# A change to a kernel

A Trainium2 kernel in raw Bass. Each change is traced through the code before it is run; then its result is given, and at the end why.

## The inputs

From the reference program:

~~~python
D_MODEL = 1024
BATCH = 1
SEQ = 512
DEPTH = 1
CHUNK = 64
QBLK = 128
ATT_HEADS = 16
ATT_HEAD_DIM = 64
ATT_WIDTH = ATT_HEADS * ATT_HEAD_DIM
POOL_WINDOWS = (2, 4, 8, 16)
POOL_GROUPS = len(POOL_WINDOWS)
POOL_WIDTH = D_MODEL
POOL_GROUP_DIM = POOL_WIDTH // POOL_GROUPS
SSM_EXPAND = 2
SSM_INNER = SSM_EXPAND * D_MODEL
SSM_HEAD_DIM = 64
SSM_HEADS = SSM_INNER // SSM_HEAD_DIM
SSM_GROUPS = 4
SSM_HEADS_PER_GROUP = SSM_HEADS // SSM_GROUPS
SSM_STATE = 128
SSM_CONV = 4
SSM_CONV_DIM = SSM_INNER + 2 * SSM_GROUPS * SSM_STATE
N_BRANCHES = 3
N_EXPERTS = 16
N_EXPERT_GROUPS = 4
EXPERTS_PER_GROUP = N_EXPERTS // N_EXPERT_GROUPS
TOP_K = 2
EXPERT_DFF = 512
MOE_BLOCK = 256
DEEPNORM_ALPHA = (2 * DEPTH) ** 0.25
DEEPNORM_BETA = (8 * DEPTH) ** -0.25
LN_EPS = 1e-5
RMS_EPS = 1e-6
IN_SPLITS = (ATT_WIDTH, ATT_WIDTH, ATT_WIDTH, ATT_HEADS, POOL_WIDTH,
             SSM_INNER, SSM_CONV_DIM, SSM_HEADS, N_BRANCHES * D_MODEL)
IN_WIDTH = sum(IN_SPLITS)
DEPTH_2 = 2
def setup_inputs(seed=0):
    out = dict(first_inputs(seed))
    for name, value in second_inputs(seed + 1).items():
        if name != "x":
            out[name + "_2"] = value
    return out
def setup_inputs(seed=0):
    import zlib
    import numpy as np
    out = dict(_drawn_inputs(seed))
    spreads = {}
    factors = {'b_forget': 44.68,
     'pool_scale': 3.384,
     'conv_b': 8.0,
     'd_skip': 6.687,
     'ssm_norm_w': 3.836,
     'b_ada': 2.943,
     'ln_ffn_b': 2.697,
     'mla_q_norm_2': 8.0,
     'mla_kv_norm_2': 8.0,
     'ssm_log_dt_2': 61.976,
     'ssm_a_re_2': 64.0,
     'ssm_a_im_2': 55.736,
     'ssm_b_re_2': 64.0,
     'ssm_b_im_2': 64.0,
     'ssm_c_re_2': 64.0,
     'ssm_c_im_2': 64.0,
     'ssm_b_glu_2': 64.0,
     'mlp_b1_2': 8.0,
     'mlp_b2_2': 6.092,
     'mod_mix_b_2': 8.0,
     'mod_ffn_b_2': 5.072,
     'ln_mix_b_2': 3.735,
     'ln_ffn_b_2': 3.889}
    for name, (base, spread) in spreads.items():
        noise = np.random.default_rng([zlib.crc32(name.encode()), seed]).standard_normal(out[name].shape)
        drawn = base * np.exp(spread * noise) if base else spread * noise
        out[name] = __import__('jax').numpy.asarray(drawn.astype(out[name].dtype))
    for name, factor in factors.items():
        out[name] = (out[name] * factor).astype(out[name].dtype)
    return out
~~~

## The kernel

This version passes the check below. Parts that the changes do not touch are left out, as marked.

~~~python
from contextlib import ExitStack, contextmanager
import math
import concourse.bass as bass
from concourse import mybir
F32 = mybir.dt.float32
I32 = mybir.dt.int32
F32R = mybir.dt.float32r
ALU = mybir.AluOpType
ACT = mybir.ActivationFunctionType
AX = mybir.AxisListType
P = 128
D = 1024
# ... lines 13 to 15 left out
STRIP = 512
FT = STRIP // P
HALF = STRIP // 2
HT = HALF // P
HEADS, HD = 16, 64
G_SSM, R_SSM, P_SSM, N_SSM = 4, 8, 64, 128
SSM_INNER = G_SSM * R_SSM * P_SSM
KG = SSM_INNER // G_SSM // P
KI = SSM_INNER // P
CONV = 4
XBC_TILES = (SSM_INNER + 2 * G_SSM * N_SSM) // P
Q0, K0, V0 = 0, D, 2 * D
F0 = 3 * D
U0 = F0 + HEADS
Z0 = U0 + D
XBC0 = Z0 + SSM_INNER
B0 = XBC0 + SSM_INNER
C0 = B0 + G_SSM * N_SSM
DT0 = XBC0 + XBC_TILES * P
GATE0 = DT0 + G_SSM * R_SSM
IN_WIDTH = GATE0 + 3 * D
POOL_WINDOWS = (2, 4, 8, 16)
PAD = max(POOL_WINDOWS)
NE, EG, DFF = 16, 4, 512
KE = DFF // P
TOP = 2
NBLK = NE + (TOP * T - NE) // P
ALPHA_1 = 2 ** 0.25
LN_EPS, RMS_EPS = 1e-5, 1e-6
MLA_HEADS, NOPE, ROPE, VD = 8, 128, 64, 128
QL, KVL = 256, 128
GC, STATE = 16, 64
S5_GROUPS = D // GC
S5_TILES = S5_GROUPS * STATE // P
DF2 = 4 * D
K2 = DF2 // P
ALPHA_2 = 4 ** 0.25
NEG = -1e30
TWO_PI = 2 * math.pi
PI_SAFE = 3.1415925
PI_A = 6.28125
PI_B = 0.0019350051879882812
PI_C = TWO_PI - PI_A - PI_B
ROUND = 12582912.0
VECTORS = [
    ("c", 8), ("b_ada", 48), ("pool_scale", 8), ("conv_b", 24), ("ssm_norm_w", 16), ("ln_mix_g", 8), ("ln_mix_b", 8),
    ("conv_w", 96), ("ln_ffn_g", 8), ("ln_ffn_b", 8), ("c_2", 8), ("mla_kv_norm_2", 1), ("mla_q_norm_2", 2),
    ("mod_mix_b_2", 48), ("mod_ffn_b_2", 48), ("ssm_a_re_2", 32),
    ("mlp_b1_2", 64), ("mlp_b2_2", 16), ("ssm_a_im_2", 32), ("ssm_d_2", 8), ("ssm_b_glu_2", 8),
    ("ln_mix_g_2", 16), ("ln_mix_b_2", 16), ("ln_ffn_g_2", 16), ("ln_ffn_b_2", 16),
]
def vector_places():
    at, places = 0, {}
    for name, rows in VECTORS:
        if at % P + rows > P:
            at += P - at % P
        places[name] = (at, rows)
        at += rows
    return places, (at + P - 1) // P
class Steps:
    def __init__(self, eng, sem, base=0):
        self.eng, self.sem, self.base, self.n = eng, sem, base, 0
    def __call__(self, ins):
        ins.then_inc(self.sem, 1)
        self.n += 1
        self.eng.wait_ge(self.sem, self.base + self.n)
    def start(self, ins):
        ins.then_inc(self.sem, 1)
        self.n += 1
        return self.n
    def after(self, n):
        self.eng.wait_ge(self.sem, self.base + n)
class Kernel:
    def __init__(self, nc, stack, ins):
        self.nc, self.stack, self.ins = nc, stack, ins
        self.finished = []
        self.ps = stack.enter_context(nc.psum_tensor("banks", [P, 8, 512], F32))
    def sb(self, name, shape, dt=F32, stack=None):
        return (stack or self.stack).enter_context(self.nc.sbuf_tensor(name, shape, dt))
    @contextmanager
# ... lines 96 to 110 stand in the diff
    k.places = places
    k.ident = k.sb("ident", [P, P])
    k.ones = k.sb("ones", [P, P])
    k.future_mask = k.sb("future_mask", [P, P])
    k.past_cap = k.sb("past_cap", [P, P])
    k.cols = k.sb("cols", [P, groups * P])
    k.eps_ln = k.sb("eps_ln", [P, 1])
    k.eps_rms = k.sb("eps_rms", [P, 1])
    k.silu_c = k.sb("silu_c", [P, 2, KD])
    k.mod = k.sb("mod", [P, 48 + 4 * 24])
    k.x = k.sb("x", [P, KD, T])
    k.neg_f = k.sb("neg_f", [HEADS, T])
    rows_of = {"conv_w": "k (j p) -> (k j) p", "ssm_a_re_2": "(j two) s -> j (two s)", "ssm_a_im_2": "(j two) s -> j (two s)"}
    with k.stage("constants", "rows_zeroed", "rows_loaded", "x_loaded", "pool_step", "consts_ready", "params_turned",
                 "params_copied", "x_turned", "x_copied", "sig_done", "vec_step") as (block, s, sb):
        rows = sb("rows", [P, groups, P])
        xt = sb("xt", [P, TB, D])
        sig = sb("sig", [P, 2, KD])
        @block.sync
        def _(sp):
            k.clear(sp)
            sp.dma_start(xt[:], k.ins["x"][0].rearrange("(b p) d -> p b d", p=P)).then_inc(s["x_loaded"], 16)
            sp.wait_ge(s["rows_zeroed"], 1)
            for name, (at, n) in places.items():
                a = k.ins[name]
                if name in ("conv_w", "ssm_a_re_2", "ssm_a_im_2"):
                    a = a[0].rearrange(rows_of[name], p=P) if name == "conv_w" else a[0].rearrange(rows_of[name], two=2)
                else:
                    a = a.rearrange("l (j p) -> (l j) p", p=P)
                sp.dma_start(rows[at % P:at % P + n, at // P, :], a).then_inc(s["rows_loaded"], 16)
        @block.gpsimd
        def _(pool):
            pool.memset(rows[:], 0.0).then_inc(s["rows_zeroed"], 1)
            pool.memset(k.ident[:], 0.0).then_inc(s["pool_step"], 1)
            pool.memset(k.ones[:], 1.0).then_inc(s["pool_step"], 1)
            pool.memset(k.future_mask[:], 0.0).then_inc(s["pool_step"], 1)
            pool.memset(k.past_cap[:], 0.0).then_inc(s["pool_step"], 1)
            pool.memset(k.eps_ln[:], LN_EPS).then_inc(s["pool_step"], 1)
            pool.memset(k.eps_rms[:], RMS_EPS).then_inc(s["pool_step"], 1)
            pool.wait_ge(s["pool_step"], 6)
            pool.affine_select(out=k.ident[:], in_=k.ident[:], compare_op=ALU.not_equal, fill=1.0, base=0,
                               pattern=[[-1, P]], channel_multiplier=1).then_inc(s["consts_ready"], 1)
            pool.affine_select(out=k.future_mask[:], in_=k.future_mask[:], compare_op=ALU.is_ge, fill=NEG, base=0,
                               pattern=[[-1, P]], channel_multiplier=1).then_inc(s["consts_ready"], 1)
            pool.affine_select(out=k.past_cap[:], in_=k.past_cap[:], compare_op=ALU.is_ge, fill=NEG, base=0,
                               pattern=[[1, P]], channel_multiplier=-1).then_inc(s["consts_ready"], 1)
        @block.tensor
        def _(pe):
            pe.wait_ge(s["consts_ready"], 3)
            pe.wait_ge(s["x_loaded"], 16)
            for c in range(KD):
                if c >= 4:
                    pe.wait_ge(s["x_copied"], c - 3)
                for b in range(TB):
                    mm = pe.transpose(ps[:, c % 4, b * P:(b + 1) * P], xt[:, b, c * P:(c + 1) * P], k.ident[:])
                mm.then_inc(s["x_turned"], 1)
            pe.wait_ge(s["rows_loaded"], 16 * len(places))
            for g in range(groups):
                mm = pe.transpose(ps[:, 4 + g // 4, (g % 4) * P:(g % 4 + 1) * P], rows[:, g, :], k.ident[:])
            mm.then_inc(s["params_turned"], 1)
        @block.scalar
        def _(act):
            for c in range(KD):
                act.wait_ge(s["x_turned"], c + 1)
                act.activation(k.x[:, c, :], ps[:, c % 4, :], ACT.Copy).then_inc(s["x_copied"], 1)
            act.wait_ge(s["params_turned"], 1)
            for g in range(0, groups, 4):
                n = min(4, groups - g) * P
                act.activation(k.cols[:, g * P:g * P + n], ps[:, 4 + g // 4, 0:n], ACT.Copy).then_inc(s["params_copied"], 1)
            act.wait_ge(s["params_copied"], (groups + 3) // 4)
            for j, name in enumerate(("c", "c_2")):
                at = places[name][0]
                act.activation(sig[:, j, :], k.cols[:, at:at + KD], ACT.Sigmoid).then_inc(s["sig_done"], 1)
        @block.vector
        def _(dve):
            dve.wait_ge(s["sig_done"], 2)
            for j, name in enumerate(("c", "c_2")):
                at = places[name][0]
                dve.tensor_tensor(k.silu_c[:, j, :], sig[:, j, :], k.cols[:, at:at + KD], ALU.mult).then_inc(s["vec_step"], 1)
    k.col = lambda name, j=0: k.cols[:, places[name][0] + j:places[name][0] + j + 1]
def strip(k, slot, kt=KD):
    return k.w[:, slot, :].rearrange("p (k n) -> p k n", k=kt)
def modulation_stage(k):
# ... lines 194 to 199 left out
    with k.stage("modulation", *names, "vec_step", "pool_step", primed=names[SLOTS:]) as (block, s, sb):
# ... lines 201 to 245 left out
        def _(act):
            done = 0
            for _, _, rounds, col, *_ in jobs:
                with act.Fori(0, rounds) as i:
                    for slot in range(SLOTS):
                        act.wait_ge(s[summed[slot]], 1 + done + i + 1)
                        act.activation(k.mod[:, bass.ds(col + (SLOTS * i + slot) * FT, FT)], ps[:, slot, 0:FT],
                                       ACT.Copy).then_inc(s[copied[slot]], 1)
# ... lines 254 to 266 left out
def norm_stage(k, name, src, dst, scale, shift):
    ps = k.ps
    with k.stage(name, "sum_done", "sq_done", "var_done", "std_done", "vec_step", "centred", "scaled", "out_done") as (block, s, sb):
# ... lines 270 to 277 left out
        def _(pe):
# ... lines 279 to 281 left out
            for c in range(KD):
                pe.wait_ge(s["sq_done"], c + 1)
# ... lines 284 to 297 left out
        def _(act):
            for c in range(KD):
                act.wait_ge(s["centred"], c + 1)
                act.activation(sq[:, c, :], xc[:, c, :], ACT.Square).then_inc(s["sq_done"], 1)
# ... lines 302 to 306 left out
def linear(k, block, s, src, pairs, x, finish, kt=KD, banks_of=None):
# ... lines 308 to 330 left out
def columns(w, first, n=STRIP):
    return w[:, bass.ds(first, n)].rearrange("(k p) n -> p k n", p=P)
class SplitProducts:
    SEMS = ("raw_loaded0", "raw_loaded1", "raw_loaded2", "raw_loaded3", "high_done", "low_done", "half_used", "x_high", "x_low")
    PRIMED = ("low_done", "half_used")
# ... lines 336 to 341 left out
    def load(self, sp, n, src, base=0):
# ... lines 343 to 347 left out
    def high(self, act, n, base=0, rounds=0):
# ... lines 349 to 354 left out
        act.activation(self.parts[:, n % 2, 0], self.raw(n), ACT.Copy).then_inc(s["high_done"], 1)
# ... lines 356 to 369 left out
class SplitLinear(SplitProducts):
# ... lines 371 to 385 left out
    def scalar(self, act, epilogue=None):
        for kk in range(KD):
            act.activation(self.x_parts[:, 0, kk], self.x[:, kk, :], ACT.Copy).then_inc(self.s["x_high"], 1)
# ... lines 389 to 443 left out
def scan_softmax(k, s, units, scores, p_tiles, pt_tiles, values, nmax, rsum, rinv):
# ... lines 445 to 499 left out
    def scalar(act, i):
# ... lines 501 to 508 left out
        def copy_turned(n):
# ... lines 510 to 513 left out
            act.activation(pt_tiles[:, n % 2, 0:(b + 1) * P], ps[:, 3 + n % 2, 0:(b + 1) * P], ACT.Copy).then_inc(s["turned_copied"], 1)
# ... lines 515 to 521 left out
def attention_stage(k, o):
    ps, w_in = k.ps, k.ins["w_in"][0]
    pairs = HEADS // 2
    with k.stage("attention", "w_loaded", "q_done", "k_done", "v_done", "qkv_copied", "f_picked", "picked_used", *SOFTMAX, primed=("exp_done", "o_copied", "qkv_copied", "scores_done", "v_done", "weighed")) as (block, s, sb):
# ... lines 526 to 565 left out
        def _(act):
            with act.Fori(0, pairs) as i:
                act.wait_ge(s["q_done"], i + 1)
                act.wait_ge(s["weighed"], 1 + len(units) * i)
                act.activation(qt[:], ps[:, 6, :], ACT.Copy, scale=HD ** -0.5).then_inc(s["qkv_copied"], 1)
                act.wait_ge(s["k_done"], i + 1)
                act.activation(kt[:], ps[:, 7, :], ACT.Copy).then_inc(s["qkv_copied"], 1)
                act.wait_ge(s["v_done"], 1 + i + 1)
                act.activation(v[:], ps[:, 6, :].rearrange("p (b n) -> p b n", b=TB), ACT.Copy).then_inc(s["qkv_copied"], 1)
                scalar(act, i)
        @block.vector
        def _(dve):
            with dve.Fori(0, pairs) as i:
                dve.wait_ge(s["scores_done"], 1 + len(units) * i)
                for hh in range(2):
                    dve.tensor_scalar(picked[:, hh, :], k.neg_f[:], k.ident[0:HEADS, bass.ds(2 * i + hh, 1)], None,
# ... lines 582 to 585 left out
                dve.tensor_copy(o[:, bass.ds(i, 1), :], ps[:, 5:6, :]).then_inc(s["o_copied"], 1)
def ssm_stage(k, ys):
# ... lines 588 to 592 left out
    with k.stage("ssm", "w_loaded", "z_loaded", "small_loaded", "dt_done", "tile_done", "tile_copied", "conv_done", "sig_done",
                 "act_done", "z_done", "z_sig", "z_gated", "zeroed", "d_loaded", "wend_in", "a_ready", "vec_step", "act_step", "acs_ready", "small_turned", "small_copied",
                 "turned", "turned_copied", "ends_done", "ends_copied", "decay_done", "xw_ready", "cb_done", "cb_copied", "state_done", "state_ready",
                 "row_done", "row_seen", "seg_ready", "seg_exp", "row_exp", "scores_ready", "y_done", "y_read", "sq_done",
                 "ms_done", "std_done", "group_done", primed=("group_done", "ms_done", "tile_done", "z_done")) as (block, s, sb):
# ... lines 598 to 624 left out
        def wcols(i, tile, j):
            at = (16 + i) if tile == 0 else (20 + i) if tile == 1 else KG * i + tile - 2
            first = convb0 if j is None else conv0 + j * XBC_TILES
            return k.cols[:, bass.ds(first + at, 1)]
# ... lines 629 to 650 left out
        def _(pe):
            with pe.Fori(0, G_SSM) as i:
# ... lines 653 to 721 left out
                for f in range(KG):
                    pe.wait_ge(s["sq_done"], KG * i + f + 1)
# ... lines 724 to 726 left out
        def _(act):
            act.wait_ge(s["small_loaded"], 32)
            act.activation(a_log[:], a_log[:], ACT.Exp).then_inc(s["a_ready"], 1)
            with act.Fori(0, G_SSM) as i:
# ... lines 731 to 734 left out
                for c in range(NC):
# ... lines 736 to 738 left out
                    act.activation(u[:, c % 2, CONV - 1:], ps[:, c, :], ACT.Copy).then_inc(s["tile_copied"], 1)
                    if c >= 1:
                        act.wait_ge(s["conv_done"], NC * i + c)
                        act.activation(sig[:, (c - 1) % 2, :], acc[:, (c - 1) % 2, :], ACT.Sigmoid).then_inc(s["sig_done"], 1)
                act.wait_ge(s["conv_done"], NC * (i + 1))
                act.activation(sig[:, (NC - 1) % 2, :], acc[:, (NC - 1) % 2, :], ACT.Sigmoid).then_inc(s["sig_done"], 1)
                act.wait_ge(s["small_turned"], i + 1)
                act.activation(small[:], ps[:, 6, 0:2 * TB * H].rearrange("p (j c h) -> p j c h", j=2, c=TB), ACT.Copy).then_inc(s["small_copied"], 1)
                act.wait_ge(s["ends_done"], i + 1)
                act.activation(ends[:], ps[:, 7, 0:TB * H].rearrange("p (c h) -> p c h", c=TB), ACT.Copy).then_inc(s["ends_copied"], 1)
# ... lines 749 to 754 left out
                for n in range(1 + TB):
                    act.wait_ge(s["turned"], (1 + TB) * i + n + 1)
                    dst = bt[:] if n == 0 else xt[:, n - 1, :].rearrange("p (b n) -> p b n", b=KG)
                    act.activation(dst, ps[:, 4 + n % 2, :].rearrange("p (b n) -> p b n", b=TB), ACT.Copy).then_inc(s["turned_copied"], 1)
                act.wait_ge(s["cb_done"], i + 1)
                act.activation(cb[:], ps[:, 6, :].rearrange("p (b n) -> p b n", b=TB), ACT.Copy).then_inc(s["cb_copied"], 1)
# ... lines 761 to 771 left out
                for f in range(KG):
# ... lines 773 to 775 left out
                    act.activation(sq[:, f % 2, :], z[:, f, :], ACT.Square).then_inc(s["sq_done"], 1)
# ... lines 777 to 779 left out
        def _(dve):
# ... lines 781 to 785 left out
            with dve.Fori(0, G_SSM) as i:
                step = Steps(dve, s["vec_step"], VEC_STEPS * i)
                dve.wait_ge(s["dt_done"], i + 1)
                step(dve.tensor_scalar(dt[:], ps[0:H, 7, :], dt_bias[:, bass.ds(i, 1)], None, ALU.add))
# ... lines 790 to 801 left out
                step(dve.tensor_scalar(t1[:], dt[:], a_log[:, bass.ds(i, 1)], -1.0, ALU.mult, ALU.mult))
# ... lines 803 to 810 left out
                def silu(c):
                    dve.wait_ge(s["sig_done"], NC * i + c + 1)
# ... lines 813 to 861 left out
                for h in range(H):
# ... lines 863 to 874 left out
                    if h % 2:
# ... lines 876 to 878 left out
                        step(dve.scalar_tensor_tensor(out=xbc[:, 2 + f, :], in0=xbc[:, 2 + f, :], scalar=d_col[:, bass.ds(KG * i + f, 1)],
# ... lines 880 to 883 left out
                for f in range(KG):
                    at = k.places["ssm_norm_w"][0] + KG * i + f
                    dve.scalar_tensor_tensor(out=ys[:, bass.ds(KG * i + f, 1), :], in0=z[:, f:f + 1, :], scalar=k.cols[:, bass.ds(at, 1)],
# ... lines 887 to 943 left out
def pool_stage(k, pooled):
    ps, w_in = k.ps, k.ins["w_in"][0]
    with k.stage("pool", "zeroed", "counted", "recip", "copied", "pooled_done", "vec_step", *LINEAR, primed=LINEAR_PRIMED) as (block, s, sb):
        u = sb("u", [P, KD, PAD + T])
        a, b = sb("a", [P, PAD + T]), sb("b", [P, PAD + T])
        count = sb("count", [P, len(POOL_WINDOWS), PAD])
# ... lines 950 to 954 left out
        def _(pool):
# ... lines 956 to 961 left out
            for g, w in enumerate(POOL_WINDOWS):
                pool.tensor_scalar(count[:, g, :], pos[:], float(w), None, ALU.min).then_inc(s["counted"], 1)
        @block.scalar
        def _(act):
            for c in range(KD):
                act.wait_ge(done[c // FT], 1 + c % FT + 1)
                act.activation(u[:, c, PAD:], ps[:, c, :], ACT.Copy).then_inc(free[c // FT], 1)
        @block.vector
        def _(dve):
            step = Steps(dve, s["vec_step"])
            dve.wait_ge(s["counted"], len(POOL_WINDOWS))
            step(dve.reciprocal(count[:], count[:]))
            for c in range(KD):
# ... lines 975 to 984 left out
                step(dve.tensor_tensor(src[:, PAD:2 * PAD], src[:, PAD:2 * PAD], count[:, g, :], ALU.mult))
# ... lines 986 to 1032 left out
def residual_stage(k, name, w, x, alpha, gate):
    ps = k.ps
    with k.stage(name, "vec_step", *SplitProducts.SEMS, primed=SplitProducts.PRIMED) as (block, s, sb):
# ... lines 1036 to 1116 left out
def dispatch_stage(k, m):
    ps = k.ps
    BIG = float(2 * NBLK * P)
    with k.stage("dispatch", "consts_ready", "pos_done", "vec_step", "h_turned", "h_copied", "h_stored", "zeros_stored",
# ... lines 1121 to 1142 left out
        def _(pool):
# ... lines 1144 to 1154 left out
            for j in range(2):
                for b in range(TB):
                    pool.indirect_dma_start(m.slot_token, bass.IndirectOffsetOnAxis(ap=m.slots[j][:, b:b + 1], axis=0),
# ... lines 1158 to 1177 left out
        def _(act):
            for n in range(2 * TB):
                act.wait_ge(s["h_turned"], n + 1)
                act.activation(ht[:, n // 2, n % 2 * 512:(n % 2 + 1) * 512], ps[:, 2 + n % 4, :], ACT.Copy).then_inc(s["h_copied"], 1)
# ... lines 1182 to 1216 left out
class Dispatch:
    def __init__(self, k, stack):
# ... lines 1219 to 1226 left out
        self.tokens_stored, self.gathered, self.y_gathered = (
            k.stack.enter_context(k.nc.semaphore(n)) for n in ("tokens_stored", "gathered", "y_gathered"))
def experts_stage(k, m):
    ps = k.ps
    w1, w3, w2 = k.ins["w_exp_gate"][0], k.ins["w_exp_up"][0], k.ins["w_exp_down"][0]
    with k.stage("experts", "index_loaded", "loaded0", "loaded1", "loaded2", "x_turned", "x_copied", "gate_done", "up_done",
                 "sig_done", "gated", "hidden_done", "hidden_turned", "hidden_copied", "down_done", "index_used", "y_copied0", "y_copied1", "y_stored", "zeroed", "x_free",
                 primed=("gate_done", "up_done", "down_done", "x_turned", "x_copied", "hidden_turned", "y_copied0",
# ... lines 1235 to 1245 left out
        def _(sp):
            k.clear(sp)
            blocks = in_use(sp)
            with sp.Fori(0, NBLK) as n, sp.If(n < blocks):
                e = sp.value_load(m.plan[0:1, bass.ds(n, 1)], min_val=0, max_val=NE - 1)
                sp.wait_ge(s["index_used"], 1 + n)
                sp.dma_start(index[:], m.slot_token[bass.ds(n * P, P), :]).then_inc(s["index_loaded"], 16)
                sp.wait_ge(s["gate_done"], 1 + n)
                sp.dma_start(strip(k, 0), w1[bass.ds(e, 1)].rearrange("e (k p) n -> p (e k) n", p=P)).then_inc(s["loaded0"], 16)
                sp.wait_ge(s["up_done"], 1 + n)
                sp.dma_start(strip(k, 1), w3[bass.ds(e, 1)].rearrange("e (k p) n -> p (e k) n", p=P)).then_inc(s["loaded1"], 16)
                sp.wait_ge(s["down_done"], 1 + 2 * n)
                sp.dma_start(strip(k, 2, KE), w2[bass.ds(e, 1)].rearrange("e (k p) n -> p (e k) n", p=P)).then_inc(s["loaded2"], 16)
        @block.gpsimd
        def _(pool):
            pool.memset(zeros[:], 0.0).then_inc(s["zeroed"], 1)
            blocks = in_use(pool)
            with pool.Fori(0, NBLK) as n, pool.If(n < blocks):
                pool.wait_ge(s["index_loaded"], 16 * (n + 1))
                pool.wait_ge(s["x_turned"], 1 + n)
                pool.sem_inc(s["x_free"], 1)
                pool.indirect_dma_start(xg[:], None, m.h_rows, bass.IndirectOffsetOnAxis(ap=index[:], axis=0)).then_inc(m.gathered, 16)
                pool.wait_ge(m.gathered, 16 * (n + 1))
                pool.sem_inc(s["index_used"], 1)
# ... lines 1270 to 1299 left out
        def _(act):
            blocks = in_use(act)
            with act.Fori(0, NBLK) as n, act.If(n < blocks):
                act.wait_ge(s["x_turned"], 1 + n + 1)
                act.wait_ge(s["up_done"], 1 + n)
                act.activation(xt[:, 0:4, :], ps[:, 0, :].rearrange("p (c n) -> p c n", c=4), ACT.Copy).then_inc(s["x_copied"], 1)
                act.wait_ge(s["gate_done"], 1 + n + 1)
                act.wait_ge(s["hidden_done"], 1 + n)
                act.activation(sig[:], ps[:, 2, :], ACT.Sigmoid).then_inc(s["sig_done"], 1)
                act.wait_ge(s["hidden_turned"], 1 + n + 1)
                act.wait_ge(s["down_done"], 1 + 2 * n)
                act.activation(ht[:], ps[:, 4, :].rearrange("p (c n) -> p c n", c=KE), ACT.Copy).then_inc(s["hidden_copied"], 1)
                act.wait_ge(s["down_done"], 1 + 2 * n + 1)
                act.wait_ge(s["y_stored"], 1 + 16 * n)
                act.activation(y[:, 0:STRIP], ps[:, 5, :], ACT.Copy).then_inc(s["y_copied0"], 1)
                act.wait_ge(s["y_copied0"], 1 + n + 1)
                act.wait_ge(s["y_copied1"], 1 + n + 1)
                act.dma_start(m.y_rows[bass.ds(n * P, P), :], y[:]).then_inc(s["y_stored"], 16)
            act.wait_ge(s["zeroed"], 1)
            with act.Fori(0, NBLK) as n, act.If(n >= blocks):
                act.dma_start(m.y_rows[bass.ds(n * P, P), :], zeros[:]).then_inc(s["y_stored"], 16)
            act.wait_ge(s["y_stored"], 1 + 16 * NBLK)
        @block.vector
        def _(dve):
            blocks = in_use(dve)
            with dve.Fori(0, NBLK) as n, dve.If(n < blocks):
# ... lines 1326 to 1328 left out
                dve.wait_ge(s["sig_done"], n + 1)
# ... lines 1330 to 1337 left out
def combine_stage(k, m, gate):
    ps = k.ps
    with k.stage("combine", "weighed", "turned", "scaled", "vec_step", "added") as (block, s, sb):
# ... lines 1341 to 1346 left out
        def _(pool):
            for b in range(TB):
                for j in range(2):
                    pool.indirect_dma_start(rows[j][:, b, :], None, m.y_rows,
                                            bass.IndirectOffsetOnAxis(ap=m.slots[j][:, b:b + 1], axis=0)).then_inc(m.y_gathered, 16)
# ... lines 1352 to 1371 left out
        def _(act):
            for c in range(KD):
# ... lines 1374 to 1376 left out
                act.activation(t[:, c % 2, :], ps[:, c, :], ACT.Copy, scale=k.mod[:, gate + c:gate + c + 1]).then_inc(s["scaled"], 1)
def output_stage(k, out):
    ps = k.ps
    with k.stage("output", "turned", "copied", "stored") as (block, s, sb):
# ... lines 1381 to 1390 left out
        def _(act):
            for n in range(2 * TB):
                act.wait_ge(s["turned"], n + 1)
                act.activation(xt[:, n // 2, n % 2 * 512:(n % 2 + 1) * 512], ps[:, n % 4, :], ACT.Copy).then_inc(s["copied"], 1)
# ... lines 1395 to 1424 left out
def latent_stage(k, cq, ckv, k_pe, cos, sin):
# ... lines 1426 to 1428 left out
    with k.stage("latent", "loaded", "freq_ready", "pos_ready", "angle_done", "vec_step", "sin_done", "proj_done", "sq_done", "ms_done",
# ... lines 1430 to 1448 left out
        def _(pe):
# ... lines 1450 to 1458 left out
            for j, (_, first, n, _) in enumerate(NORMS):
                pe.wait_ge(s["sq_done"], first + n)
# ... lines 1461 to 1464 left out
        def _(act):
# ... lines 1466 to 1468 left out
            for c in range(3):
                act.wait_ge(s["proj_done"], c + 1)
                act.activation(sq[:, c, :], ps[:, 1 + c, :], ACT.Square).then_inc(s["sq_done"], 1)
# ... lines 1472 to 1506 left out
def latent_attention_stage(k, cq, ckv, k_pe, cos, sin, o):
# ... lines 1508 to 1510 left out
    with k.stage("latent_attention", "w_loaded", "qn_done", "qp_done", "kn_done", "v_done", "copied", "q_turned", "rope_step", *SOFTMAX, primed=("copied", "exp_done", "o_copied", "scores_done", "v_done", "weighed")) as (block, s, sb):
# ... lines 1512 to 1525 left out
        def _(sp):
            k.clear(sp)
            with sp.Fori(0, MLA_HEADS) as i:
                sp.wait_ge(s["v_done"], 1 + i)
                sp.dma_start(wq[:], columns(k.ins["mla_w_qb_2"][0], i * (NOPE + ROPE), NOPE + ROPE)).then_inc(s["w_loaded"], 16)
                sp.dma_start(wkv[:], k.ins["mla_w_kvb_2"][0][:, bass.ds(i * (NOPE + VD), NOPE + VD)]).then_inc(s["w_loaded"], 16)
# ... lines 1532 to 1551 left out
        def _(act):
            with act.Fori(0, MLA_HEADS) as i:
                act.wait_ge(s["qn_done"], i + 1)
                act.wait_ge(s["weighed"], 1 + TB * i)
                act.activation(qn[:], ps[:, 6, :], ACT.Copy, scale=scale).then_inc(s["copied"], 1)
                act.wait_ge(s["kn_done"], i + 1)
                act.activation(kn[:], ps[:, 6, :], ACT.Copy).then_inc(s["copied"], 1)
                act.wait_ge(s["v_done"], 1 + i + 1)
                act.activation(v[:], ps[:, 7, :].rearrange("p (b n) -> p b n", b=TB), ACT.Copy).then_inc(s["copied"], 1)
                scalar(act, i)
        @block.vector
        def _(dve):
            with dve.Fori(0, MLA_HEADS) as i:
# ... lines 1565 to 1572 left out
                dve.tensor_copy(o[:, bass.ds(i, 1), :], ps[:, 5:6, :]).then_inc(s["o_copied"], 1)
def mlp_stage(k, name, layer, first):
# ... lines 1575 to 1581 left out
    with k.stage(name, "h_done", "consts_done", "relu_done", "squared", "hidden_high", "hidden_low", "vec_step", *SplitProducts.SEMS,
                 primed=SplitProducts.PRIMED + ("relu_done", "squared", "hidden_high", "hidden_low", "vec_step")) as (block, s, sb):
# ... lines 1584 to 1591 left out
        def _(sp):
            k.clear(sp)
            with sp.Fori(0, STEPS) as i:
                for n in range(N):
                    if n < UP:
                        src = columns(w1, i * (HK * P) + n * HALF, HALF)
                    else:
                        g, chunk = (n - UP) // 2, (n - UP) % 2
                        src = w2[bass.ds(i * (HK * P) + chunk * D, D), g * HALF:(g + 1) * HALF].rearrange("(k p) n -> p k n", p=P)
# ... lines 1601 to 1618 left out
        def _(act):
            for c in range(KD):
# ... lines 1621 to 1625 left out
                act.activation(h_parts[:, 0, c], h[:, c % 2, :], ACT.Copy).then_inc(s["x_high"], 1)
            with act.Fori(0, STEPS) as i:
                def high(n):
                    mul.high(act, n, N * i, N // 4 * i)
                def relu(n):
                    act.wait_ge(s["half_used"], 1 + N * i + n + 1)
                    for c in range(n * HT, (n + 1) * HT):
                        act.wait_ge(s["squared"], 1 + HK * i + max(c - 1, 0))
                        act.activation(r[:, c % 2, :], ps[:, bank_of(n, c % HT), :], ACT.Relu,
                                       bias=k.cols[:, bass.ds(b1 + HK * i + c, 1)]).then_inc(s["relu_done"], 1)
                def hidden_high(n):
                    if n == 0:
                        act.wait_ge(s["half_used"], 1 + N * i)
                    for c in range(n * HT, (n + 1) * HT):
                        act.wait_ge(s["squared"], 1 + HK * i + c + 1)
                        act.activation(hidden[:, 0, c], q[:, c % 2, :], ACT.Copy).then_inc(s["hidden_high"], 1)
# ... lines 1642 to 1651 left out
        def _(dve):
# ... lines 1653 to 1656 left out
            with dve.Fori(0, STEPS) as i:
# ... lines 1658 to 1667 left out
                def add(n):
                    g = (n - UP) // 2
                    dve.wait_ge(s["half_used"], 1 + N * i + n + 1)
                    for c in range(g * HT, (g + 1) * HT):
                        step(dve.tensor_scalar(h[:, c % 2, :], ps[:, bank_of(n, c % HT), :], bias2[:, bass.ds(KD * i + c, 1)],
                                               k.mod[:, gate + c:gate + c + 1], ALU.add, ALU.mult))
                        step(dve.scalar_tensor_tensor(out=k.x[:, c, :], in0=k.x[:, c, :], scalar=keep[:, bass.ds(i, 1)],
# ... lines 1675 to 1694 left out
class S5Tables:
    def __init__(self, sb):
# ... lines 1697 to 1699 left out
        self.b_t = sb("b_t", [P, 2, KD, P])
        self.c_t = sb("c_t", [P, 3, KD, P])
def s5_tables_stage(k, tab):
    ps = k.ps
    J = S5_TILES
    with k.stage("s5_tables", "loaded", "exp_done", "vec_step", "b_ready", "c_ready", "zeroed", "b_turned", "b_copied", "c_turned", "c_copied") as (block, s, sb):
# ... lines 1706 to 1731 left out
        def _(pool):
            pool.memset(b_bd[:], 0.0).then_inc(s["zeroed"], 1)
            pool.memset(tab.turn_a[:, 0, :, 0:1], 1.0).then_inc(s["zeroed"], 1)
            pool.memset(tab.turn_a[:, 1, :, 0:1], 0.0).then_inc(s["zeroed"], 1)
        @block.scalar
        def _(act):
# ... lines 1738 to 1740 left out
            act.activation(tab.mag[:], t1[:], ACT.Exp).then_inc(s["exp_done"], 1)
# ... lines 1742 to 1744 left out
            for n in range(2 * KD):
                if n % 4 == 0:
                    act.wait_ge(s["b_turned"], n // 4 + 1)
                    act.activation(tab.b_t[:, n // 8, n % 8:n % 8 + 4, :], ps[:, n // 4, :].rearrange("p (b n) -> p b n", b=4),
                                   ACT.Copy).then_inc(s["b_copied"], 1)
            for n in range(4):
# ... lines 1751 to 1753 left out
                if n < 2:
                    act.activation(tab.c_t[:, 0, at:at + 4, :], src, ACT.Copy).then_inc(s["c_copied"], 1)
                act.activation(tab.c_t[:, 1 if n < 2 else 2, at:at + 4, :], src, ACT.Copy, scale=-1.0).then_inc(s["c_copied"], 1)
        @block.tensor
        def _(pe):
            pe.wait_ge(s["b_ready"], 4)
            for n in range(2 * KD):
                mm = pe.transpose(ps[:, n // 4, n % 4 * P:(n % 4 + 1) * P],
                                  b_bd[:, n // 8, n % 8 * 4:n % 8 * 4 + 4, :].rearrange("p j c -> p (j c)"), k.ident[:])
                if n % 4 == 3:
                    mm.then_inc(s["b_turned"], 1)
            pe.wait_ge(s["c_ready"], 4)
            for n in range(2 * KD):
                mm = pe.transpose(ps[:, 4 + n // 4, n % 4 * P:(n % 4 + 1) * P], c_bd[:, n // 8, n % 8, :], k.ident[:])
                if n % 4 == 3:
                    mm.then_inc(s["c_turned"], 1)
        @block.vector
        def _(dve):
            step = Steps(dve, s["vec_step"])
            dve.wait_ge(s["exp_done"], 1)
            step(dve.tensor_tensor(angle[:], li, dt[:], ALU.mult))
            step(dve.tensor_tensor(t1[:], lr, dt[:], ALU.mult))
            reduced_angle(step, dve, rs[:], turns[:], angle[:], 0.0)
            reduced_angle(step, dve, rc[:], turns[:], angle[:], math.pi / 2)
            dve.wait_ge(s["exp_done"], 4)
            step(dve.tensor_tensor(t1[:], tab.mag[:], rc[:], ALU.mult))
            step(dve.tensor_scalar(t1[:], t1[:], -1.0, None, ALU.add))
            step(dve.tensor_tensor(t2[:], tab.mag[:], rs[:], ALU.mult))
            step(dve.tensor_tensor(c_re[:], t1[:], lr, ALU.mult))
            step(dve.tensor_tensor(turns[:], t2[:], li, ALU.mult))
            step(dve.tensor_tensor(c_re[:], c_re[:], turns[:], ALU.add))
            step(dve.tensor_tensor(c_im[:], t2[:], lr, ALU.mult))
            step(dve.tensor_tensor(turns[:], t1[:], li, ALU.mult))
            step(dve.tensor_tensor(c_im[:], c_im[:], turns[:], ALU.subtract))
            step(dve.tensor_tensor(t1[:], lr, lr, ALU.mult))
            step(dve.tensor_tensor(t2[:], li, li, ALU.mult))
            step(dve.tensor_tensor(t1[:], t1[:], t2[:], ALU.add))
            step(dve.reciprocal(t1[:], t1[:]))
            step(dve.tensor_tensor(c_re[:], c_re[:], t1[:], ALU.mult))
            step(dve.tensor_tensor(c_im[:], c_im[:], t1[:], ALU.mult))
            def over(m, n):
                return m.rearrange("p (j o) -> p j o", o=1).to_broadcast([P, J, n])
            dve.wait_ge(s["zeroed"], 3)
            for out, (a, b), op in ((0, (c_re, c_im), ALU.subtract), (1, (c_im, c_re), ALU.add)):
                step(dve.tensor_tensor(b_out[:], b_raw[:, 0], over(a[:], GC), ALU.mult))
                step(dve.tensor_tensor(b_tmp[:], b_raw[:, 1], over(b[:], GC), ALU.mult))
                for half in range(2):
                    rows = slice(half * STATE, (half + 1) * STATE)
                    dve.tensor_tensor(b_bd[rows, out, :, half * GC:(half + 1) * GC], b_out[rows], b_tmp[rows], op).then_inc(s["b_ready"], 1)
                dve.wait_ge(s["b_ready"], 2 * out + 2)
            step(dve.tensor_reduce(odd[:, 1:2], k.ident[:].rearrange("p (j two c) -> p j two c", two=2, c=GC)[:, :, 1, :], AX.XY, ALU.add))
            step(dve.tensor_scalar(odd[:, 0:1], odd[:, 1:2], -1.0, 1.0, ALU.mult, ALU.add))
            for j in range(2):
                for half in range(2):
                    dve.tensor_scalar(c_bd[:, j, :, half * STATE:(half + 1) * STATE], c_raw[:, j], odd[:, half:half + 1], None,
                                      ALU.mult).then_inc(s["c_ready"], 1)
            def times(out, n, at, a, first):
                re, im = a[:, 0, :, first:first + n], a[:, 1, :, first:first + n]
                wr, wi = (a[:, j, :, at - 1:at].to_broadcast([P, J, n]) for j in range(2))
                ore, oim = out[:, 0, :, at:at + n], out[:, 1, :, at:at + n]
                step(dve.tensor_tensor(ore, re, wr, ALU.mult))
                step(dve.tensor_tensor(tmp[:, :, 0:n], im, wi, ALU.mult))
                step(dve.tensor_tensor(ore, ore, tmp[:, :, 0:n], ALU.subtract))
                step(dve.tensor_tensor(oim, re, wi, ALU.mult))
                step(dve.tensor_tensor(tmp[:, :, 0:n], im, wr, ALU.mult))
                step(dve.tensor_tensor(oim, oim, tmp[:, :, 0:n], ALU.add))
            for j, m in enumerate((rc, rs)):
                step(dve.tensor_copy(tab.turn_b[:, j, :, 0:1], m[:].rearrange("p (j o) -> p j o", o=1)))
            n = 1
            while n < SB:
                times(tab.turn_b, n, n, tab.turn_b, 0)
                n *= 2
            for j in range(2):
                step(dve.tensor_copy(tab.turn_a[:, j, :, 1:2], tab.turn_b[:, j, :, SB - 1:SB]))
            n = 1
            while n < T // SB:
                times(tab.turn_a, n, n + 1, tab.turn_a, 1)
                n *= 2
def s5_scan_stage(k, tab, u, g):
    ps = k.ps
    NT = S5_TILES // KD
    GELU = 2 * math.sqrt(2 / math.pi)
# ... lines 1836 to 1842 stand in the diff
        w, m = sb("w", [P, 2, T]), sb("m", [P, 2, T])
        z = sb("z", [P, 2, T])
        pr = sb("pr", [P, 2, 4, T])
        y, q = sb("y", [P, T]), sb("q", [P, T])
        @block.sync
        def _(sp):
            k.clear(sp)
# ... lines 1850 to 1866 stand in the diff
                    t = [tt[:, r, :].rearrange("p (a b) -> p a b", a=A) for r in range(2)]
                    step.start(pool.tensor_tensor(c, ar, br, ALU.mult))
                    first = step.start(pool.tensor_tensor(t[0], ai, bi, ALU.mult))
                    step.start(pool.tensor_tensor(sn, ar, bi, ALU.mult))
                    second = step.start(pool.tensor_tensor(t[1], ai, br, ALU.mult))
                    step.after(first)
                    pool.tensor_tensor(c, c, t[0], ALU.subtract).then_inc(s["table_done"], 1)
                    step.after(second)
                    pool.tensor_tensor(sn, sn, t[1], ALU.add).then_inc(s["table_done"], 1)
                    pool.wait_ge(s["table_done"], 2 * (NT * i + j + 1))
                assert step.n == TABLE_STEPS * NT
        @block.tensor
        def _(pe):
            with pe.Fori(0, KD) as i:
                pe.wait_ge(s["staged"], 3 * (i + 1))
                def inputs(j):
                    if j >= 2:
                        pe.wait_ge(s["table_used"], 1 + NT * i + j - 1)
                    else:
                        pe.wait_ge(s["table_used"], 1 + NT * i)
                    rows = slice(32 * j, 32 * j + 32)
                    for r in range(2):
                        mm = pe.matmul(ps[:, 2 * (j % 2) + r, :], bk[rows, r, :], uk[rows, :], start=True, stop=True)
                    mm.then_inc(s["bu_done"], 1)
                inputs(0)
                pe.wait_ge(s["y_out"], 1 + i)
# ... lines 1893 to 1899 stand in the diff
                    mm.then_inc(s["y_done"], 1)
# ... lines 1901 to 1906 stand in the diff
                act.activation(q[:], q[:], ACT.Sigmoid, scale=GELU).then_inc(s["sig_done"], 1)
        @block.vector
        def _(dve):
            with dve.Fori(0, KD) as i:
                step = Steps(dve, s["vec_step"], VEC * i)
                for j in range(NT):
                    c, sn = turn[:, j % 2, 0, :], turn[:, j % 2, 1, :]
                    br, bi = ps[:, 2 * (j % 2), :], ps[:, 2 * (j % 2) + 1, :]
                    dve.wait_ge(s["table_done"], 2 * (NT * i + j + 1))
                    dve.wait_ge(s["bu_done"], NT * i + j + 1)
                    step.start(dve.tensor_tensor(w[:, 0, :], c, br, ALU.mult))
                    re = step.start(dve.tensor_tensor(m[:, 0, :], sn, bi, ALU.mult))
                    step.start(dve.tensor_tensor(w[:, 1, :], c, bi, ALU.mult))
                    dve.tensor_tensor(m[:, 1, :], sn, br, ALU.mult).then_inc(s["table_used"], 1)
                    step.after(re)
                    re = step.start(dve.tensor_tensor(w[:, 0, :], w[:, 0, :], m[:, 0, :], ALU.add))
                    dve.wait_ge(s["table_used"], 1 + NT * i + j + 1)
                    im = step.start(dve.tensor_tensor(w[:, 1, :], w[:, 1, :], m[:, 1, :], ALU.subtract))
                    mag = tab.mag[:, bass.ds(NT * i + j, 1)].to_broadcast([P, T])
                    step.after(re)
                    re = step.start(dve.tensor_tensor_scan(z[:, 0, :], mag, w[:, 0, :], 0.0, ALU.mult, ALU.add))
                    step.after(im)
                    im = step.start(dve.tensor_tensor_scan(z[:, 1, :], mag, w[:, 1, :], 0.0, ALU.mult, ALU.add))
                    if j >= 2:
                        dve.wait_ge(s["y_done"], NT * i + j - 1)
                    step.after(re)
                    step.start(dve.tensor_tensor(pr[:, j % 2, 0, :], c, z[:, 0, :], ALU.mult))
                    step.start(dve.tensor_tensor(pr[:, j % 2, 3, :], sn, z[:, 0, :], ALU.mult))
                    step.after(im)
                    dve.tensor_tensor(pr[:, j % 2, 1, :], sn, z[:, 1, :], ALU.mult)
                    dve.tensor_tensor(pr[:, j % 2, 2, :], c, z[:, 1, :], ALU.mult).then_inc(s["products_done"], 1)
                dve.wait_ge(s["y_done"], NT * (i + 1))
                dve.wait_ge(s["g_done"], 1 + i)
                dve.scalar_tensor_tensor(out=y[:], in0=uk[:], scalar=k.cols[:, bass.ds(k.places["ssm_d_2"][0] + i, 1)], in1=ps[:, 4, :],
                                         op0=ALU.mult, op1=ALU.add).then_inc(s["y_out"], 1)
                dve.wait_ge(s["y_out"], 1 + i + 1)
                dve.wait_ge(s["sq_done"], i + 1)
                step(dve.tensor_scalar(q[:], q[:], 0.044715, 1.0, ALU.mult, ALU.add))
                dve.tensor_tensor(q[:], q[:], y[:], ALU.mult).then_inc(s["inner_done"], 1)
                dve.wait_ge(s["sig_done"], i + 1)
                dve.tensor_tensor(g[:, bass.ds(i, 1), :], y[:].rearrange("p (o t) -> p o t", o=1), q[:].rearrange("p (o t) -> p o t", o=1),
                                  ALU.mult).then_inc(s["g_done"], 1)
                assert step.n == VEC, step.n
def project_stage(k, name, w, dst):
    ps = k.ps
    with k.stage(name, "copied", *SplitProducts.SEMS, primed=SplitProducts.PRIMED) as (block, s, sb):
        lin = SplitLinear(k, block, s, sb, w, k.h)
        @block.scalar
        def _(act):
            def copy(n):
                act.wait_ge(s["half_used"], 1 + n + 1)
                for c in range(n * HT, (n + 1) * HT):
                    act.activation(dst[:, c, :], ps[:, c, :], ACT.Copy).then_inc(s["copied"], 1)
            lin.scalar(act, copy)
        @block.vector
        def _(dve):
            lin.vector(dve)
def glu_stage(k, g, z):
    ps, w = k.ps, k.ins["ssm_w_glu_2"][0]
    with k.stage("glu", "sig_done", "gated", *SplitProducts.SEMS, primed=SplitProducts.PRIMED) as (block, s, sb):
        lin = SplitLinear(k, block, s, sb, w, g)
        sig = sb("sig", [P, 2, T])
        @block.scalar
        def _(act):
            def sigmoid(n):
                act.wait_ge(s["half_used"], 1 + n + 1)
                for c in range(n * HT, (n + 1) * HT):
                    if c >= 2:
                        act.wait_ge(s["gated"], c - 1)
                    act.activation(sig[:, c % 2, :], ps[:, c, :], ACT.Sigmoid, bias=k.col("ssm_b_glu_2", c)).then_inc(s["sig_done"], 1)
            lin.scalar(act, sigmoid)
        @block.vector
        def _(dve):
            def gated(n):
                for c in range(n * HT, (n + 1) * HT):
                    dve.wait_ge(s["sig_done"], c + 1)
                    dve.tensor_tensor(z[:, c, :], g[:, c, :], sig[:, c % 2, :], ALU.mult).then_inc(s["gated"], 1)
            lin.vector(dve, gated)
def second_block(k, dump):
    col = lambda name, layer: (lambda c: k.col(name, layer * KD + c))
    for layer in range(2):
        mix, ffn = 48 + 48 * layer, 72 + 48 * layer
        with ExitStack() as branch:
# ... lines 1990 to 1999 left out
            else:
                g = sb("g", [P, KD, T])
                with ExitStack() as scan:
                    u = k.sb("u", [P, KD, T], stack=scan)
                    project_stage(k, "s5_in", k.ins["ssm_w_in_2"][0], u)
                    tab = S5Tables(lambda n, shape: k.sb(n, shape, stack=scan))
                    s5_tables_stage(k, tab)
                    s5_scan_stage(k, tab, u, g)
# ... lines 2008 to 2087 left out
~~~

## The check

Each version is built for the chip and then run in the instruction-level simulator with its race detector on. The run must end, and the outputs must be finite and agree with the reference within bounds. A version can fail by a data race, a semaphore race, a deadlock, NaN or inf, wrong values, a read of memory that it has not written, or a refusal by the build. The simulator fills memory that was never written with NaN and refuses most reads of bytes that still belong to an earlier tile.

## Change 1, to the kernel above

~~~diff
--- before.py
+++ after.py
@@ -96,15 +96,15 @@
     def stage(self, name, *sems, primed=()):
         with ExitStack() as stack:
             s = {x: stack.enter_context(self.nc.semaphore(f"{name}_{x}")) for x in sems}
-            self.primed = [s[x] for x in primed]
+            self.primed = [(s[x], primed.count(x)) for x in dict.fromkeys(primed)]
             with self.nc.Block() as block:
                 yield block, s, lambda n, shape, dt=F32: self.sb(f"{name}_{n}", shape, dt, stack)
             self.finished = list(s.values())
     def clear(self, sp):
         for x in self.finished:
             sp.sem_clear(x)
-        for x in self.primed:
-            sp.sem_inc(x, 1)
+        for x, n in self.primed:
+            sp.sem_inc(x, n)
 def constants_stage(k):
     nc, ps = k.nc, k.ps
     places, groups = vector_places()
@@ -1836,7 +1836,7 @@
     VEC, TABLE_STEPS = NT * 9 + 1, 6
     A = T // 32
     with k.stage("s5_scan", "staged", "bu_done", "table_step", "table_done", "vec_step", "products_done", "table_used", "y_done", "y_out",
-                 "sq_done", "inner_done", "sig_done", "g_done", primed=("g_done", "table_used", "y_out")) as (block, s, sb):
+                 "sq_done", "inner_done", "sig_done", "g_done", primed=("g_done", "table_used", "y_out", "products_done", "products_done")) as (block, s, sb):
         uk, bk, ck = sb("uk", [P, T]), sb("bk", [P, 2, P]), sb("ck", [P, 3, P])
         ta, tb = sb("ta", [P, 2, A]), sb("tb", [P, 2, 32])
         turn, tt = sb("turn", [P, 2, 2, T]), sb("tt", [P, 2, T])
@@ -1850,17 +1850,12 @@
         @block.gpsimd
         def _(pool):
             with pool.Fori(0, KD) as i:
-                pool.wait_ge(s["y_out"], 1 + i)
-                pool.tensor_copy(uk[:], u[:, bass.ds(i, 1), :].rearrange("p o t -> p (o t)")).then_inc(s["staged"], 1)
-                pool.tensor_copy(bk[:], tab.b_t[:, :, bass.ds(i, 1), :].rearrange("p r o n -> p r (o n)")).then_inc(s["staged"], 1)
-                pool.tensor_copy(ck[:], tab.c_t[:, :, bass.ds(i, 1), :].rearrange("p r o n -> p r (o n)")).then_inc(s["staged"], 1)
                 step = Steps(pool, s["table_step"], TABLE_STEPS * NT * i)
                 for j in range(NT):
                     tile = bass.ds(NT * i + j, 1)
                     step(pool.tensor_copy(ta[:], tab.turn_a[:, :, tile, 0:A].rearrange("p r o a -> p r (o a)")))
                     step(pool.tensor_copy(tb[:], tab.turn_b[:, :, tile, :].rearrange("p r o b -> p r (o b)")))
-                    if j >= 2:
-                        pool.wait_ge(s["products_done"], NT * i + j - 1)
+                    pool.wait_ge(s["products_done"], 2 + NT * i + j - 1)
                     ar, ai = (ta[:, r, :].rearrange("p (a b) -> p a b", b=1).to_broadcast([P, A, 32]) for r in range(2))
                     br, bi = (tb[:, r:r + 1, :].to_broadcast([P, A, 32]) for r in range(2))
                     c, sn = (turn[:, j % 2, r, :].rearrange("p (a b) -> p a b", a=A) for r in range(2))
@@ -1893,7 +1888,7 @@
                 for j in range(NT):
                     if j + 1 < NT:
                         inputs(j + 1)
-                    pe.wait_ge(s["products_done"], NT * i + j + 1)
+                    pe.wait_ge(s["products_done"], 2 + NT * i + j + 1)
                     rows = slice(32 * j, 32 * j + 32)
                     for n, r in enumerate((0, 1, 2, 2)):
                         mm = pe.matmul(ps[rows, 4, :], ck[:, r, 32 * j:32 * j + 32], pr[:, j % 2, n, :], start=(n == 0), stop=(n == 3))
@@ -1901,6 +1896,10 @@
         @block.scalar
         def _(act):
             with act.Fori(0, KD) as i:
+                act.wait_ge(s["y_out"], 1 + i)
+                act.activation(uk[:], u[:, bass.ds(i, 1), :].rearrange("p o t -> p (o t)"), ACT.Copy).then_inc(s["staged"], 1)
+                act.activation(bk[:], tab.b_t[:, :, bass.ds(i, 1), :].rearrange("p r o n -> p r (o n)"), ACT.Copy).then_inc(s["staged"], 1)
+                act.activation(ck[:], tab.c_t[:, :, bass.ds(i, 1), :].rearrange("p r o n -> p r (o n)"), ACT.Copy).then_inc(s["staged"], 1)
                 act.wait_ge(s["y_out"], 1 + i + 1)
                 act.activation(q[:], y[:], ACT.Square).then_inc(s["sq_done"], 1)
                 act.wait_ge(s["inner_done"], i + 1)
~~~

### Trace

**Step 1. The hunks.**
- `stage`/`clear`: `self.primed` becomes pairs `(s[x], primed.count(x))`, and `clear` issues `sp.sem_inc(x, n)`. This touches every primed stage.
- `s5_scan` header: `"products_done"` is listed twice in `primed`, so its start value is 2.
- gpsimd: the `y_out` wait and the three copies into `uk`, `bk`, `ck` (three `staged` increments) go. The `products_done` wait loses `if j >= 2` and gains 2. It guards `turn[:, j % 2]`.
- tensor: the `products_done` wait before the y matmuls (bank 4, `pr`, `ck`) gains 2.
- scalar: a `y_out` wait and three `ACT.Copy` instructions into `uk`, `bk`, `ck` are added, each incrementing `staged`.

**Step 2. Priming in the other stages.** The old code issued one `sem_inc(x, 1)` per entry, and the new one issues a single increment by the entry's count. Distinct names still get 1: attention lists six different names, and mlp adds `relu_done`, `squared`, `hidden_high`, `hidden_low`, `vec_step` to `low_done`, `half_used`. Even a repeated name would reach its old total. `primed` is a tuple or a slice (`names[SLOTS:]`), both of which have `count`. The only printed reader of `self.primed` is `clear`, which now unpacks pairs. The other stages' values do not move.

**Step 3. Constants.** `S5_TILES` = 64·64/128 = 32, KD = 8, NT = 4. With m = NT·i + j, m runs 0 to 31. NT is even, so slot j % 2 equals m % 2.

**Step 4. Does the pool wait protect `turn`?** The wait is `2 + NT * i + j - 1` = m + 1 on a semaphore that starts at 2, so it asks for m − 1 real product increments.
- m=0 waits for 1 and m=1 for 2. The prime meets both, and slots 0 and 1 are untouched.
- m=2 waits for 3: one real increment, tile 0 finished. Tile 0 was the last user of slot 0.
- m=4 (i=1, j=0) waits for 5: three real, tiles 0 to 2 finished. Slot 0 last belonged to tile 2.
- m=5 waits for 6: tile 3 finished, last user of slot 1.
- m=31 waits for 32: 30 real, tiles 0 to 29.

The VectorE readers of `c`, `sn` end with the `pr[:, j % 2, 2, :]` product that carries the increment. The product just before it reads `sn` with no increment of its own. VectorE is a strict FIFO per the Trainium skill's TensorE page, and its VectorE page says the next operation normally starts only when the pipe has emptied. The m−2 hand-off is the one the passing version used for j = 2, 3. Slot reuse across the i boundary, formerly covered by `y_out`, is now covered by this count.

**Step 5. Is the prime ordered before VectorE's first increment of `products_done`?** VectorE first waits `table_done >= 2`. Pool produces that only after `wait_ge(products_done, 1)`, and before any real increment only SP's `sem_inc(x, 2)` can satisfy that. So the prime precedes tile 0's product. All later increments come from VectorE alone, in queue order. No wait has two possible sources.

**Step 6. PE side.** `2 + NT * i + j + 1` = m + 3 means m + 1 real products: tile m's `pr` is ready. First trip: 3; middle m=17: 20; last: 34, and the final total is 2 + 32 = 34. The two printed waiters are both shifted, and VectorE and ScalarE never wait on this semaphore.

**Step 7. Pool without `y_out`.** Its first instruction is now `step(pool.tensor_copy(ta...))`, which increments `table_step` before anything proves that SP's `clear` has run. Could the clear erase it? `clear` acts on `self.finished`, the previous stage's semaphores, so this matters only if numbers were handed straight back. `s5_tables` already starts pool with three unguarded `zeroed` increments, and its `zeroed` is sixth of eleven names after a project stage with ten. Immediate reuse would put that increment under the clear in the accepted version. The new increment stands in the same position, and its counts are intact: two `step` plus four `start` = 6 per tile, 24 per trip, base 24·i.

Data: `ta`, `tb`, `tt` are pool's own. `tab.turn_a` and `tab.turn_b` were written in the earlier block. `tt` is safe from the next tile because of `wait_ge(table_done, 2 * (m + 1))`.

**Step 8. ScalarE copies, first trip.** `wait_ge(y_out, 1)` is met by the prime, then `staged` reaches 3. PE waits `3 * (i + 1)` = 3, so all three copies have completed. VectorE's later read of `uk` follows `bu_done`, which follows that wait.

Trip i=1: the wait is 2. That `y_out` increment is attached to the instruction that reads `uk`, after `y_done >= 4`, so all y matmuls reading `ck` are over. Each tile's `pr` needed `bu_done`, so the input matmuls reading `bk` and `uk` are over too. The overwrite is ordered. At i=7 the wait is 8 and `staged` ends at 24.

**Step 9. Does ScalarE's order make a cycle?** In trip i it stages, waits `y_out >= i + 2`, squares, waits `inner_done`, applies the sigmoid. VectorE's trip i needs `sq_done` and `sig_done` of i only. Staging for i+1 follows `sig_done` of i, which depends on nothing from i+1. PE stalls on `staged` until then, having given all four `y_done`. Pool can prepare tiles 4i+4 and 4i+5 meanwhile: m=4 needs tile 2, m=5 needs tile 3. It then holds at m=6 for tile 4, which can run once staging is done. Every chain moves forward.

**Step 10. Operands.** All new operands are fp32 in SBUF: `uk` [128,512], `bk` [128,2,128], `ck` [128,3,128], with matching inputs after the rearranges. The partition is dim 0 throughout. `Copy` takes no bias tensor, and the ScalarE page puts cheap functions such as copy in every table set. An fp32 copy keeps the values. `u`, `tab.b_t`, `tab.c_t` were filled in earlier blocks. No tensor is added, so space is unchanged.

**Step 11. Remaining PSUM uses.** Banks 0 to 3 are still reused through `table_used`: 1 + 4i at j < 2, then 1 + 4i + j − 1. Bank 4 is gated by `y_out`. The new copies touch no PSUM.

**Step 12. Weighing.** No fault was found. The riskiest new access is pool writing `turn[:, 0]` at i=1, j=0 while VectorE still works in trip 0. The line `pool.wait_ge(s["products_done"], 2 + NT * i + j - 1)` closes it with the prime of two. Some doubt stays about the semaphore allocator behind step 7. The forecast is that the check is met.

Verdict before the run: it passes the check (chance of passing: 92 in 100).

### Result

The version passed the check.

## Why change 1 passed

A near version failed with a semaphore race:

~~~text
SemaphoreRace: DVE (I-9530) increments semaphore 243:s5_scan_products_done from 2 to 3 and is not ordered after Pool (I-9291)'s wait for it >= 2, which can be met by SP (I-9217) (incremented it to 2) and also by this update: on hardware the wait may pass after either.
~~~

From that version to this one:

~~~diff
--- before.py
+++ after.py
@@ -97,5 +97,5 @@
         with ExitStack() as stack:
             s = {x: stack.enter_context(self.nc.semaphore(f"{name}_{x}")) for x in sems}
-            self.primed = [s[x] for x in primed]
+            self.primed = [(s[x], primed.count(x)) for x in dict.fromkeys(primed)]
             with self.nc.Block() as block:
                 yield block, s, lambda n, shape, dt=F32: self.sb(f"{name}_{n}", shape, dt, stack)
@@ -104,6 +104,6 @@
         for x in self.finished:
             sp.sem_clear(x)
-        for x in self.primed:
-            sp.sem_inc(x, 1)
+        for x, n in self.primed:
+            sp.sem_inc(x, n)
 def constants_stage(k):
     nc, ps = k.nc, k.ps
~~~

The place most likely to break is the prime of `products_done`. Pool's first two tiles, both in trip i=0, wait in `pool.wait_ge(s["products_done"], 2 + NT * i + j - 1)` for 1 at tile 0 and 2 at tile 1, and both are meant to be met by the prime alone.

The near version primed with `sp.sem_inc(x, 1)` once per entry, so the value went 0, 1, 2. The wait for 1 could pass after the first increment. Pool could then build tile 0's table and VectorE could finish its products. Nothing therefore put SP's second increment before VectorE's, and Pool's wait for 2 had two possible sources. The message names this pair: SP "incremented it to 2", and DVE's update "from 2 to 3" is not ordered after Pool's wait `>= 2`.

`sp.sem_inc(x, n)` with `primed.count(x)` moves the semaphore from 0 to 2 in one step. Tile 0's wait for 1 now passes only with the whole prime in place. VectorE's first product needs `table_done` of at least 2, which Pool gives only after that wait. Later updates come from VectorE alone, so the wait for 2 is met by SP's increment. An increment that a wait did not count is safe when it is ordered after the wait or after the increments that the wait counted; VectorE's is now ordered after SP's.

The trace in hindsight. The forecast was right. Step 5 decided it: it derives that only SP's `sem_inc(x, 2)` can satisfy the wait for 1, so the prime precedes VectorE's first increment. That holds because the prime is a single increment. Step 2 notes the single increment but judges it only by its total, and step 12 ranks the `turn` reuse above it.

Step 7 is false in "`zeroed` is sixth of eleven names": the `s5_tables` stage lists ten, with `zeroed` sixth. Its conclusion rested on a guess about semaphore numbering. The pass shows no reported race between the clear and `table_step` in the simulator. Nothing was run on a chip.

To carry over. When a semaphore is primed above 1 and a waiter accepts a lower value, check that each real increment which a wait does not count is ordered after that wait or after the increments that it counted.
